# A change to a kernel

A Trainium2 kernel in raw Bass. Each change is traced through the code before it is run; then its result is given, and at the end why.

## The inputs

From the reference program:

~~~python
D_MODEL = 1024
BATCH = 1
SEQ = 256
DEPTH = 2
N_MIXERS = 2
D_FF = 4 * D_MODEL
NORM_EPS = 1e-6
GLA_HEADS = 4
GLA_DK = D_MODEL // 2 // GLA_HEADS
GLA_DV = D_MODEL // GLA_HEADS
GLA_GATE_RANK = 16
GLA_TAU = 16.0
GLA_CHUNK = 64
GLA_IN = 2 * GLA_HEADS * GLA_DK + 2 * D_MODEL + GLA_GATE_RANK
DIFF_HEADS = 8
DIFF_DH = D_MODEL // DIFF_HEADS // 2
DIFF_DV = 2 * DIFF_DH
DIFF_IN = 3 * D_MODEL
ROPE_THETA = 500000.0
ROPE_DIM = DIFF_DH // 4
Q_BLOCK = 128
N_GLA = (DEPTH + 1) // 2
N_DIFF = DEPTH // 2
EPS = 1e-6
BLOCK = 128
RET_HEADS = D_MODEL // 256
RET_DK = 256
RET_DV = 2 * RET_DK
RET_QK = RET_HEADS * RET_DK
RET_V = RET_HEADS * RET_DV
RET_IN = 2 * RET_QK + 2 * RET_V
ROPE_BASE = 10000.0
SB_HEADS = D_MODEL // 64
SB_DH = 64
SB_IN = 3 * SB_HEADS * SB_DH
D_FF_2 = 2816
CONV_W = 3
_drawn_inputs = setup_inputs
def setup_inputs(seed=0):
    out = dict(first_inputs(seed))
    for name, value in second_inputs(seed + 1).items():
        if name != "x":
            out[name + "_2"] = value
    return out
def setup_inputs(seed=0):
    import zlib
    import numpy as np
    out = dict(_drawn_inputs(seed))
    spreads = {}
    factors = {'gla_b_a': 3.28,
     'gla_b_r': 8.0,
     'gla_norm_g': 3.488,
     'diff_subln_g': 3.161,
     'sb_norm_2': 5.107,
     'ffn_norm_2': 3.095,
     'ffn_conv_b_2': 3.135,
     'final_norm_2': 2.82}
    for name, (base, spread) in spreads.items():
        noise = np.random.default_rng([zlib.crc32(name.encode()), seed]).standard_normal(out[name].shape)
        drawn = base * np.exp(spread * noise) if base else spread * noise
        out[name] = __import__('jax').numpy.asarray(drawn.astype(out[name].dtype))
    for name, factor in factors.items():
        out[name] = (out[name] * factor).astype(out[name].dtype)
    return out
~~~

## The kernel

This version passes the check below. Parts that the changes do not touch are left out, as marked.

~~~python
import math
import numpy as np
import concourse.bass as bass
from concourse import mybir
from contextlib import ExitStack
P = 128
T = 256
TT = T // P
D = 1024
KT = D // P
DEPTH = 2
F_MLP = 4 * D
EPS = 1e-6
GH_, GDK, GDV, GCH = 4, 128, 256, 64
GRANK, GTAU = 16, 16.0
DH_, DDH, DDV = 8, 64, 128
ROPE_DIM, ROPE_THETA = 16, 500000.0
# ... lines 18 to 22 left out
NSLOT = 4
CHUNK = 2048
LAMBDA_INIT = 0.8 - 0.6 * math.exp(-0.3)
NEG = -2.0 ** 100
ROUND = 1.5 * 2.0 ** 23
# ... lines 28 to 34 stand in the diff
C_DQ = C_M0 + 2 * UNITS
C_DK, C_DV, C_DO = C_DQ + 4, C_DQ + 8, C_DQ + 12
C_M1 = C_DQ + 16
C_RQ = C_M1 + 2 * UNITS
C_RK, C_RV, C_RG, C_RO = C_RQ + 4, C_RQ + 8, C_RQ + 16, C_RQ + 24
C_F0 = C_RQ + 32
C_SQ = C_F0 + 3 * GROUPS
# ... lines 42 to 44 left out
SH_T, SC_T, SH_C, SC_C, GA_T, GA_C = range(6)
PART_OF = [0, 1, 3, 4, 2, 5]
ROW_GATES = (GA_T, 6 + GA_T, 6 + GA_C)
ADA_PARTS = 6 * DEPTH
ADA_STEPS = ADA_PARTS * KT
ADA_RING = 4
COL_C = 0
COL_ADAB = COL_C + KT
# ... lines 53 to 58 left out
NCOL = COL_CONV + 2 * 2 * FT * (CONV + 1)
# ... lines 60 to 62 left out
S_CAUS = S_SCAN + T
# ... lines 64 to 66 left out
S_INVF = S_NO + P
S_ONE = S_INVF + ROPE_DIM // 2
S_HALF = S_ONE + 1
NSHP = S_HALF + 8
# ... lines 71 to 78 left out
def build(nc, x_d, pos_d, stream_d, ada_d, cols_d, shp_d, retc_d, wa_d, wa2_d, br_d, gng_d, lam_d, sub_d,
# ... lines 80 to 85 left out
    with ctx:
# ... lines 87 to 97 left out
        acc = sb("acc", [P, D])
        ada_offset = nc.sbuf_base
        ada = sb("ada", [P, ADA_RING, D])
        cols = sb("cols", [P, NCOL])
        shp = sb("shp", [P, NSHP])
        mod = sb("mod", [P, ADA_PARTS * KT])
# ... lines 104 to 148 left out
        hid_hi = at("hid_hi", 7168, [2, 2, T], f32r)
        hid_lo = at("hid_lo", 8192, [2, 2, T], f32r)
# ... lines 151 to 185 left out
        ps = ctx.enter_context(nc.psum_tensor("ps", [P, 8, 512], f32))
# ... lines 187 to 193 left out
        ada_more = [sem(f"ada_more{i}") for i in range(ADA_RING)]
        ada_half = sem("ada_half")
        ada_step = sem("ada_step")
        ada_pe = sem("ada_pe")
        srow_done = sem("srow_done")
        ada_mm = sem("ada_mm")
        mod_done = sem("mod_done")
# ... lines 201 to 217 left out
        fc_tr = sem("fc_tr")
        hh_done = sem("hh_done")
        hl_done = sem("hl_done")
# ... lines 221 to 253 left out
        relu_done = sem("relu_done")
        sqh_done = sem("sqh_done")
        hid_done = sem("hid_done")
# ... lines 257 to 264 left out
        dtr_act = sem("dtr_act")
# ... lines 266 to 297 left out
        sq_done = sem("sq_done")
        rqk_done = sem("rqk_done")
        block = ctx.enter_context(nc.Block())
        (TR_N0, TR_GO, TR_N1, TR_N2, TR_DO, TR_N3, TR_N4, TR_RA, TR_RB, TR_N5, TR_N6, TR_N7) = range(12)
# ... lines 302 to 317 left out
        def split_of(stage, t, b):
            return HL_BASE[stage] + 4 * t + b + 1
# ... lines 320 to 323 left out
        def early_slot(s):
            r = s - ADA_RING
            if 0 <= r < 2 * NSLOT:
                return raw[:, r // 2, (r % 2) * D:(r % 2 + 1) * D], early_in[r], 16
            return ada[:, s % ADA_RING, :], ada_in[s % ADA_RING], 16 if s < ADA_RING else 32
        def slot_visit(c):
            return c if isinstance(c, tuple) else (c % NSLOT, c // NSLOT)
# ... lines 331 to 340 stand in the diff
            return (4, 6, 2)[p % 3]
        def bcast(ap, n):
# ... lines 343 to 345 left out
        def _(sp):
            sp.dma_start(cols[:, :], cols_d).then_inc(cols_in, 16)
            for s in range(2 * KT):
                part, k = s % 2, s // 2
                if s >= ADA_RING + 2 * NSLOT:
                    if part:
                        sp.wait_ge(ada_pe, (s - 2 * NSLOT - ADA_RING) // 2 + 1)
                    else:
                        sp.wait_ge(ada_step, s - 2 * NSLOT - ADA_RING + 2)
                if s == 2:
                    sp.dma_start(x[:, :, :], x_d).then_inc(x_in, 16)
                if s == 3:
                    sp.dma_start(shp[:, :], shp_d).then_inc(shp_in, 16)
                first = (part * KT + k) * P
                place, landed, _ = early_slot(s)
                sp.dma_start(place, ada_d[first:first + P, :]).then_inc(landed, 16)
            for c in range(NSLOT):
                sp.wait_ge(ada_step, ADA_RING + 2 * c + 2)
                sp.wait_ge(ada_pe, ADA_RING // 2 + c + 1)
                sp.dma_start(raw[:, c, :], stream_d[c * P:(c + 1) * P, :]).then_inc(raw_in[c], 16)
            with sp.Fori(1, NCHUNK // NSLOT) as i:
                for s in range(NSLOT):
                    sp.wait_ge(lo_done[s], i)
                    sp.dma_start(raw[:, s, :], stream_d[bass.ds((i * NSLOT + s) * P, P), :]).then_inc(raw_in[s], 16)
# ... lines 370 to 378 left out
        def _(pool):
# ... lines 380 to 394 left out
            def ada_load(s):
                pool.wait_ge(ada_step, s - ADA_RING + 1)
                pool.dma_start(ada[:, s % ADA_RING, :], ada_d[s * P:(s + 1) * P, :]).then_inc(ada_more[s % ADA_RING], 16)
# ... lines 398 to 402 left out
            pool.wait_ge(hl_done, 4)
            pool.memset(g_q[:, :, :, :, :], 0.0).then_inc(qzero, 1)
            for s in range(2 * KT + ADA_RING, 5 * KT):
                ada_load(s)
            pool.wait_ge(*y_read(Y_GR, 3))
            gate_bias(0)
            for h in range(GH_):
# ... lines 410 to 423 stand in the diff
                inverse_rms(stat[:, 1, 2 * h:2 * h + 2], stat[:, 0, 2 * h:2 * h + 2], 2, DDV).then_inc(drs, 1)
            for s in range(10 * KT + 6 + ADA_RING, 11 * KT + ADA_RING):
                ada_load(s)
            norm(3)
            gate_bias(2)
            for s in range(11 * KT + ADA_RING, ADA_STEPS):
                ada_load(s)
            pool.wait_ge(ada_step, ADA_STEPS)
            pool.dma_start(retc[:, :], retc_d).then_inc(retc_in, 16)
            pool.wait_ge(ada_mm, ADA_PARTS)
            pool.dma_start(acc[:, :], fg_d).then_inc(fg_in, 16)
            for t in range(TT):
                pool.wait_ge(mean_done, TT * 4 + t + 1)
                pool.tensor_tensor(rstd[:, 4 + 2 * t:6 + 2 * t], ssq[:, 10 + 2 * t:12 + 2 * t],
                                   shp[:, S_HALF:S_HALF + 2], ALU.pow).then_inc(rstd_done, 1)
            pool.dma_start(acc[:, :], fn_d).then_inc(fn_in, 16)
# ... lines 440 to 445 left out
        def _(act):
            ac = Count(act_chain)
            def hi(c):
                if not isinstance(c, tuple) and c >= NCHUNK:
                    return
                s, v = slot_visit(c)
                act.wait_ge(raw_in[s], v * 16 + 16)
                if isinstance(c, tuple) or v:
                    act.wait_ge(used[s], v)
                act.activation(w_hi[:, s, :], raw[:, s, :], ACT.Copy).then_inc(hi_done[s], 1)
            def square(x_count, n, dst=sq_out):
# ... lines 457 to 459 left out
                part = slice(half * 512, (half + 1) * 512)
                act.activation(dst[:, t, part], x[:, t, part], ACT.Square, scale=D ** -0.5,
                               accum_out=ssq[:, 2 * half + t:2 * half + t + 1]).then_inc(ssq_done, 1)
            def square_scaled(n):
                t, half = n // 2, n % 2
                act.wait_ge(xf_done, n + 1)
                part = slice(half * 512, (half + 1) * 512)
                act.activation(sq_fg[t][:, half, :], xn[:, t, part], ACT.Square, scale=D ** -0.5,
                               accum_out=ssq[:, 6 + 2 * half + t:7 + 2 * half + t]).then_inc(ssq_done, 1)
            def norm_tile(stage, t, scale_col, bias_col):
                for b in range(4):
                    if b % 2 == 0:
                        act.wait_ge(tr_done, 4 * stage + 2 * t + b // 2 + 1)
                    for kt in (2 * b, 2 * b + 1):
                        src = ps[:, 4 + 2 * t + kt // 4, (kt % 4) * P:(kt % 4 + 1) * P]
                        last = act.activation(h32[:, kt, t * P:(t + 1) * P], src, ACT.Identity,
                                              bias=bias_col(kt) if bias_col else 0.0, scale=scale_col(kt))
                    last.then_inc(hh_done, 1)
# ... lines 478 to 546 left out
            act.activation(maskr[:, P:4 * P], shp[:, S_CAUS:S_CAUS + 3 * P], ACT.Copy).then_inc(mask_done, 1)
# ... lines 548 to 558 left out
            act.activation(g_t[:, :, :], g_t[:, :, :], ACT.Ln, bias=shp[:, S_ONE:S_ONE + 1]).then_inc(ln_done, 1)
# ... lines 560 to 588 left out
            hi(C_M0)
            hi(C_M0 + 1)
            act.wait_ge(gsc_done, 2)
            boundary(1, X_GLA, TR_N1, lambda kt: gsc[:, KT + kt:KT + kt + 1],
# ... lines 593 to 626 stand in the diff
                     lambda kt: mod[:, (6 + SH_T) * KT + kt:(6 + SH_T) * KT + kt + 1], C_DQ)
            def d_features(dst, n):
                for b in range(4):
                    act.wait_ge(dtr, n + b + 1)
                    act.activation(dst[:, 2 * b:2 * b + 2, :].rearrange("p k t -> p (k t)"), ps[:, 4 + b, :],
                                   ACT.Copy).then_inc(dtr_act, 1)
            for c in range(C_DQ, C_DQ + 3):
# ... lines 634 to 780 left out
        def _(dve):
# ... lines 782 to 785 left out
            def lo(c):
                if not isinstance(c, tuple) and c >= NCHUNK:
                    return
                s, v = slot_visit(c)
                dve.wait_ge(hi_done[s], v + 1)
                dve.tensor_tensor(w_lo[:, s, :], raw[:, s, :], w_hi[:, s, :].bitcast(f32), ALU.subtract)\
                    .then_inc(lo_done[s], 1)
            def add_step(s, k, place, landed, fill, inc=1):
                dve.wait_ge(landed, fill)
                for half, done in ((slice(0, 512), ada_half), (slice(512, D), ada_step)):
                    rows, ck = place[:, half], csil[:, k:k + 1]
                    if k == 0:
                        dve.tensor_scalar(acc[:, half], rows, ck, None, ALU.mult).then_inc(done, inc)
                    else:
                        dve.wait_ge(done, s)
                        dve.scalar_tensor_tensor(acc[:, half], rows, ck, acc[:, half], ALU.mult, ALU.add)\
                            .then_inc(done, inc)
            def steps(first, n):
                for s in range(first, first + n):
                    if s % KT == 0:
                        dve.wait_ge(ada_mm, s // KT)
                    add_step(s, s % KT, ada[:, s % ADA_RING, :], ada_more[s % ADA_RING], 16 * ((s - 2 * KT) // ADA_RING + 1))
            def finish_part(p, bank):
                dve.wait_ge(ada_mm, p + 1)
                dve.tensor_tensor(mod[:, p * KT:(p + 1) * KT], ps[:, bank, 0:KT],
                                  cols[:, COL_ADAB + p * KT:COL_ADAB + (p + 1) * KT], ALU.add).then_inc(mod_done, 1)
# ... lines 812 to 827 left out
            def norm_split(stage):
                for b in range(4):
# ... lines 830 to 833 left out
                    dve.tensor_tensor(h_lo[:, pair, :], h32[:, pair, :], h_hi[:, pair, :].bitcast(f32), ALU.subtract)\
                        .then_inc(hl_done, 1)
            def split_tile(stage, t, first, n):
                for b in range(first, first + n):
                    part = slice(2 * b, 2 * b + 2), slice(t * P, (t + 1) * P)
                    dve.wait_ge(hh_done, split_of(stage, t, b))
                    link(dve.tensor_copy(h_hi[:, *part], h32[:, *part]))
                    dve.tensor_tensor(h_lo[:, *part], h32[:, *part], h_hi[:, *part].bitcast(f32), ALU.subtract)\
                        .then_inc(hl_done, 1)
            def split_stage(stage, dst, src_hi):
                for b in range(4):
                    dve.wait_ge(hh_done, HL_BASE[stage] + b + 1)
                    dve.tensor_tensor(dst[:, 2 * b:2 * b + 2, :].rearrange("p k t -> p (k t)"), ps[:, 4 + b, :],
                                      src_hi[:, 2 * b:2 * b + 2, :].rearrange("p k t -> p (k t)").bitcast(f32),
                                      ALU.subtract).then_inc(hl_done, 1)
            def make_diag(p):
                dve.wait_ge(mod_done, p + 1)
                for kt in range(KT):
                    last = dve.tensor_scalar(diag[:, kt, :], ident, mod[:, p * KT + kt:p * KT + kt + 1], None, ALU.mult)
                last.then_inc(diag_done, 1)
            def row_gate(n):
                dve.wait_ge(ada_mm, ROW_GATES[n] + 1)
                dve.wait_ge(gate_in, 16 * (n + 1))
                for j in range(2):
                    half = slice(j * 512, (j + 1) * 512)
                    last = dve.tensor_tensor(row[:, half], row[:, half], ps[:, 6 + j, :], ALU.subtract)
                last.then_inc(mod_done, 1)
# ... lines 861 to 867 left out
            def add_plain(y, b):
                dve.wait_ge(*y_written(y, b))
                half = slice((b % 2) * 512, (b % 2 + 1) * 512)
                dve.tensor_tensor(x[:, b // 2, half], x[:, b // 2, half], ps[:, b, :], ALU.add).then_inc(x_done, 1)
            def boundary(add, y, k, stage, c0):
                add(y, 0)
                add(y, 1)
                norm_mean(k, 0)
                scale_tile(k, 0)
                add(y, 2)
                split_tile(stage, 0, 0, 3)
                add(y, 3)
                split_tile(stage, 0, 3, 1)
                norm_mean(k, 1)
                scale_tile(k, 1)
                split_tile(stage, 1, 0, 4)
                lo(c0 + 2)
                lo(c0 + 3)
            def early_step(k):
                add_step(2 * k, k, *early_slot(2 * k), 2)
            def angles():
                dve.wait_ge(small_in, 16 * 7)
                link(dve.tensor_copy(stat[:, 0, 0:TT], posi[:, :]))
                for t in range(TT):
                    last = dve.tensor_scalar(ang[:, 0, t, :], shp[:, S_INVF:S_INVF + 8], stat[:, 0, t:t + 1], None,
# ... lines 893 to 922 left out
            dve.tensor_reduce(lamc[:, 0:2], lamp[:, :, :], AX, ALU.add).then_inc(lam_sum, 1)
# ... lines 924 to 994 left out
            for b in range(2):
                dve.wait_ge(sc_mm, b + 1)
                dve.tensor_tensor(g_sm[:, 2 * b:2 * b + 2, :, :].rearrange("p h t k -> p (h t) k"),
                                  ps[:, 4 + b, :].rearrange("p (a k) -> p a k", a=4),
                                  bcast(shp[:, S_GLAM:S_GLAM + P], 4), ALU.mult).then_inc(sm_done, 1)
            def state(h):
# ... lines 1001 to 1008 left out
                dve.scalar_tensor_tensor(st[:, 2, :], st[:, 1, :], el[:, 4 * h + 2:4 * h + 3], kv[2],
                                         ALU.mult, ALU.add).then_inc(st_done, 1)
# ... lines 1011 to 1013 left out
            for b in range(4):
                dve.wait_ge(*y_written(Y_GR, b))
                half = slice((b % 2) * 512, (b % 2 + 1) * 512)
                dve.tensor_tensor(g_r[:, b // 2, half], ps[:, b, :], row[:, half], ALU.add).then_inc(y_dve, 1)
# ... lines 1018 to 1034 left out
            steps(4 * KT + 4, 4)
            lo(C_GO + 4)
            norm_scale(1, SC_C)
            lo(C_GO + 5)
# ... lines 1039 to 1095 stand in the diff
            def rotate(q, done):
                v = q[:, :, :].rearrange("p t (g k) -> p t g k", k=DDH)
                x1, x2 = v[:, :, :, 0:8], v[:, :, :, 8:16]
# ... lines 1099 to 1107 left out
                each(ALU.mult, r[1], a2, sin)
                each(ALU.mult, r[2], a2, cos)
                link(each(ALU.mult, r[3], a1, sin))
# ... lines 1111 to 1140 stand in the diff
                m = d_st[:, r, 0, :].rearrange("p (i t) -> p i t", i=2)
                dve.tensor_reduce(m[:, :, 1], ps[:, b:b + 2, 0:2 * P], AX, ALU.max, negate=True)
                dve.tensor_reduce(m[:, :, 0], ps[:, b:b + 2, 2 * P:3 * P], AX, ALU.max, negate=True).then_inc(ds_max, 1)
            def d_combine(h):
                r, par = h % 3, h % 2
# ... lines 1146 to 1187 left out
            steps(10 * KT + 6, 2)
            lo(C_DO + 4)
            norm_scale(3, 6 + SC_C)
            lo(C_DO + 5)
# ... lines 1192 to 1198 stand in the diff
                t, half = b // 2, slice((b % 2) * 512, (b % 2 + 1) * 512)
                dve.wait_ge(x_done, X_M1 - 3 + b)
                dve.tensor_tensor(xn[:, t, half], x[:, t, half], acc[:, half], ALU.mult).then_inc(xf_done, 1)
            def both_means(t):
                dve.wait_ge(ssq_done, ssq_before(4) + 4 * t + 4)
                link(dve.scalar_tensor_tensor(ssq[:, 10 + 2 * t:11 + 2 * t], ssq[:, t:t + 1], EPS, ssq[:, 2 + t:3 + t],
                                              ALU.add, ALU.add))
                link(dve.scalar_tensor_tensor(ssq[:, 11 + 2 * t:12 + 2 * t], ssq[:, 10 + 2 * t:11 + 2 * t], EPS,
                                              ssq[:, 6 + t:7 + t], ALU.mult, ALU.add))
                dve.tensor_tensor(ssq[:, 11 + 2 * t:12 + 2 * t], ssq[:, 11 + 2 * t:12 + 2 * t], ssq[:, 8 + t:9 + t],
                                  ALU.add).then_inc(mean_done, 1)
# ... lines 1210 to 1229 left out
            for n in range(2 * RH_):
                dst, h = (r_q, n) if n < RH_ else (r_k, n - RH_)
                dve.wait_ge(*((fc_tr, 2 * 2 + n + 1) if n < 2 else multiplied(C_RQ + n)))
# ... lines 1233 to 1271 left out
            def ffn(layer, c0):
                def earlier_taps(g, value):
                    G = GROUPS * layer + g
                    dve.wait_ge(cv_act if value else cg_act, G + 1)
# ... lines 1276 to 1283 left out
                    last.then_inc(cv_dve if value else cg_dve, 1)
                c = c0 + 4
                for g in range(GROUPS):
                    G = GROUPS * layer + g
                    par = g % 2
                    earlier_taps(g, 0)
                    lo(c)
                    earlier_taps(g, 1)
# ... lines 1292 to 1297 stand in the diff
                    lo(c + 1)
                    c += 2
                    if 0 < g < GROUPS - 1:
# ... lines 1301 to 1306 left out
            def s_soft(p):
# ... lines 1308 to 1310 left out
                dve.scalar_tensor_tensor(s_b[:, p % 3, 1, :, :], ps[:, s_bank(p):s_bank(p) + 2, 0:3 * P], 0.0,
                                         s_b[:, p % 3, 0, :, :], ALU.max, ALU.add).then_inc(spm, 1)
# ... lines 1313 to 1338 left out
        def _(pe):
            def chunk_ready(c):
                s, v = slot_visit(c)
                pe.wait_ge(hi_done[s], v + 1)
                pe.wait_ge(lo_done[s], v + 1)
                return s
            def rows(c, lhs_hi, lhs_lo, start, stop, bank_free=None):
                s = chunk_ready(c)
                def step(k, t, n, p):
                    first = start and k == 0 and p == 0
                    if first and bank_free:
                        pe.wait_ge(*bank_free(2 * t + n))
                    lhs = (lhs_hi, lhs_hi, lhs_lo)[p](k, t)
                    w = (w_hi, w_lo, w_hi)[p][:, s, k * D + n * 512:k * D + (n + 1) * 512]
                    return pe.matmul(ps[:, 2 * t + n, :], lhs, w, start=first, stop=stop and k == 1 and p == 2)
                if stop:
                    for t in range(TT):
                        for n in range(2):
                            for k in range(2):
                                for p in range(3):
                                    last = step(k, t, n, p)
                            if 2 * t + n < 3:
                                last.then_inc(y_part, 1)
                else:
                    for k in range(2):
                        for t in range(TT):
                            for p in range(3):
                                for n in range(2):
                                    last = step(k, t, n, p)
                last.then_inc(used[s], 1)
            def last_two(a, b, lhs, ready, between):
                slots = chunk_ready(a), chunk_ready(b)
                for t in range(TT):
                    for n in range(2):
                        for second, s in enumerate(slots):
                            if t == n == 0 and second:
                                pe.wait_ge(*ready)
                            for k in range(2):
                                high, low = lhs(second, k, t)
                                for p in range(3):
                                    w = (w_hi, w_lo, w_hi)[p][:, s, k * D + n * 512:k * D + (n + 1) * 512]
                                    last = pe.matmul(ps[:, 2 * t + n, :], (high, high, low)[p], w, start=False,
                                                     stop=second == k == 1 and p == 2)
                            if t == n == 1 and not second:
                                last.then_inc(used[s], 1)
                                between()
                        if 2 * t + n < 3:
                            last.then_inc(y_part, 1)
                last.then_inc(used[slots[1]], 1)
            def norm_tile(k, t):
                pe.wait_ge(nd_done, TT * k + t + 1)
                for kt in range(KT):
                    last = pe.transpose(ps[:, 4 + 2 * t + kt // 4, (kt % 4) * P:(kt % 4 + 1) * P],
                                        xn[:, t, kt * P:(kt + 1) * P], ident)
                    if kt % 4 == 3:
                        last.then_inc(tr_done, 1)
            def first_two(c0, k, stage, i):
                slots = chunk_ready(c0), chunk_ready(c0 + 1)
                for t in range(TT):
                    for second, s in enumerate(slots):
                        for kt in range(KT):
                            if not second and kt % 2 == 0:
                                pe.wait_ge(hl_done, split_of(stage, t, kt // 2))
# ... lines 1402 to 1408 left out
                            if second and t == 1 and kt == 1:
                                turn(i, 0)
                        last.then_inc(used[s] if t else fc_mm, 1)
            def turn(i, which):
                pe.wait_ge(fc_done, 4 * i + 3 + which)
                for f in range(2):
                    for t in range(TT):
                        last = pe.transpose(ps[:, 4 + which, f * T + t * P:f * T + (t + 1) * P],
# ... lines 1417 to 1436 stand in the diff
                def lhs(second, k, t):
                    kt = 2 * (i0 + second) + k
                    return hb[:, kt, t * P:(t + 1) * P], lb[:, kt, t * P:(t + 1) * P]
                return lhs
            def h_rows(c, i, n, bank_free=None, hb=h_hi, lb=h_lo, fresh=None):
                kt = 2 * (i % 4)
                if fresh is not None:
# ... lines 1444 to 1452 stand in the diff
                        wh, wl = w_hi[:, s, first:first + P], w_lo[:, s, first:first + P]
                        pe.matmul(out, wh, h_hi[:, kt, :], start=kt == 0, stop=False)
                        pe.matmul(out, wh, h_lo[:, kt, :], start=False, stop=False)
                        last = pe.matmul(out, wl, h_hi[:, kt, :], start=False, stop=kt == KT - 1)
                last.then_inc(used[s], 1)
            def transposes(stage, src, ready):
                for b in range(4):
                    pe.wait_ge(*ready(b))
                    if stage == TR_RB:
                        pe.wait_ge(hl_done, HL_BASE[TR_RA] + b + 1)
# ... lines 1463 to 1477 left out
            def sum_part(p, bank):
                pe.wait_ge(ada_step, max(p + 1, 2) * KT)
                if p:
                    pe.wait_ge(mod_done, p)
                for j in range(KT):
                    last = pe.matmul(ps[:, bank, j:j + 1], acc[:, j * P:(j + 1) * P], shp[:, S_ONE:S_ONE + 1],
                                     start=True, stop=True)
                last.then_inc(ada_mm, 1)
            def gate():
# ... lines 1487 to 1491 left out
            def row_gate(n):
                pe.wait_ge(ada_step, (ROW_GATES[n] + 1) * KT)
                for j in range(2):
                    last = pe.matmul(ps[:, 6 + j, :], shp[:, S_NO:S_NO + P], acc[:, j * 512:(j + 1) * 512],
                                     start=True, stop=True)
                last.then_inc(ada_mm, 1)
            pe.wait_ge(csil_done, 1)
            for k in range(KT):
                place, landed, fill = early_slot(2 * k + 1)
# ... lines 1501 to 1552 left out
            pe.wait_ge(mod_done, 4)
# ... lines 1554 to 1560 left out
            def chunk_states(h):
# ... lines 1562 to 1568 left out
                for c, out in enumerate((ps[:, b, 0:GDV], ps[:, b + 1, 0:GDV], ps[:, b, GDV:2 * GDV])):
                    part = slice((c % 2) * GCH, (c % 2 + 1) * GCH)
# ... lines 1571 to 1591 left out
            h_rows(C_GO, 0, 4, fresh=TR_GO)
            h_rows(C_GO + 1, 1, 4, fresh=TR_GO)
            pe.wait_ge(hl_done, HL_BASE[TR_GO + 1])
# ... lines 1595 to 1641 stand in the diff
                        pe.wait_ge(dtr_act, b + 1)
                    for j in range(2):
                        for t in range(TT):
                            kt = 2 * b + j
                            last = pe.transpose(ps[:, 4 + b, j * T + t * P:j * T + (t + 1) * P],
# ... lines 1647 to 1667 stand in the diff
            def d_scores(h):
                if h >= 3:
# ... lines 1670 to 1681 left out
            pe.wait_ge(dtr_act, 8)
# ... lines 1683 to 1685 left out
            for h in range(DH_):
                par = h % 2
# ... lines 1688 to 1700 left out
                pe.matmul(o(1), d_at[:, par, 0:P], v(0), start=True, stop=False)
                pe.matmul(o(1), d_at[:, par, P:2 * P], v(1), start=False, stop=True)
                pe.matmul(o(0), d_at[:, par, 2 * P:3 * P], v(0), start=True, stop=True).then_inc(do_mm, 1)
            transposes(TR_DO, d_o, lambda b: (o_done, GH_ + 2 * b + 2))
            h_rows(C_DO, 0, 4, fresh=TR_DO)
            h_rows(C_DO + 1, 1, 4, fresh=TR_DO)
# ... lines 1707 to 1713 stand in the diff
                    pe.wait_ge(c_dve, N_C_RET + n - 3)
                cols_chunk(C_RQ + n, 4 + n % 4)
                if n == 2:
                    turn(2, 1)
            for i in range(4):
                h_rows(C_RV + i, i, 4)
# ... lines 1720 to 1747 left out
            pe.wait_ge(hl_done, HL_BASE[TR_RA + 1])
# ... lines 1749 to 1757 left out
            pe.wait_ge(hl_done, HL_BASE[TR_RB] + 3)
            last_two(C_RO + 6, C_RO + 7, h_pair(2), (hl_done, HL_BASE[TR_RB + 1]), lambda: norm_tile(5, 0))
            def ffn(layer, c0, stage):
                B = GROUPS * layer
                def up(g, value):
                    if g >= 2:
                        pe.wait_ge(cv_dve if value else cg_dve, B + g - 1)
                    cols_chunk(ffn_chunk(c0, g, value), 4 + 2 * (g % 2) + value)
# ... lines 1766 to 1780 stand in the diff
                done = 2 * UNITS + B + GROUPS
                pe.wait_ge(hid_done, done - 1)
                last_two(ffn_chunk(c0, GROUPS - 2, 2), ffn_chunk(c0, GROUPS - 1, 2), hidden, (hid_done, done),
                         (lambda: norm_tile(6, 0)) if layer == 0 else (lambda: None))
# ... lines 1785 to 1846 left out
def shape_constants():
    shp = np.zeros((P, NSHP), np.float32)
# ... lines 1849 to 1852 left out
    shp[:, S_CAUS:S_CAUS + 2 * P] = np.tile(np.where(c <= r, 0.0, NEG), 2)
# ... lines 1854 to 1872 left out
def stream(inputs):
    def cols(w, first, n):
        w = w[:, first:first + n].reshape(KT, P, n // 256, 256)
        return list(w.transpose(2, 1, 0, 3).reshape(n // 256, P, CHUNK))
    def rows(w, first=0, n=D):
        w = w[:, first:first + n]
        k = w.shape[0] // 256
        return list(w.reshape(k, 2, P, n).transpose(0, 2, 1, 3).reshape(k, P, CHUNK))
    out = []
    g = inputs["gla_w_in"][0]
    hk = GH_ * GDK
# ... lines 1884 to 1893 stand in the diff
    out += mlp(1)
    r = inputs["ret_w_in_2"][0]
    qk = RH_ * RDK
    out += cols(r, 0, qk) + cols(r, qk, qk)
    for n in range(4):
        out += rows(r, 2 * qk + n * D)
    out += rows(inputs["ret_w_out_2"][0])
    def ffn(layer):
# ... lines 1902 to 1910 stand in the diff
    out += ffn(1)
    assert len(out) == NCHUNK
    return np.concatenate(out, axis=0)
def kernel(**inputs):
# ... lines 1915 to 1923 left out
    cols = np.concatenate([per_feature(a[n]) for n in ("c", "ada_b", "norm_g", "ret_norm_2", "ffn_norm_2", "sb_norm_2",
# ... lines 1925 to 1927 left out
    shp, retc = shape_constants()
# ... lines 1929 to 1954 left out
~~~

## The check

Each version is built for the chip and then run in the instruction-level simulator with its race detector on. The run must end, and the outputs must be finite and agree with the reference within bounds. A version can fail by a data race, a semaphore race, a deadlock, NaN or inf, wrong values, a read of memory that it has not written, or a refusal by the build. The simulator fills memory that was never written with NaN and refuses most reads of bytes that still belong to an earlier tile. The race detector takes semaphore waits and drains, with what follows from them, as order. Queue order serves between TensorE's matmuls and transposes, except in the row-tile case below; on another engine it does not order a compute instruction's write after an earlier compute instruction's read, whatever the distance. It also counts as data races, when nothing orders them, two engines on one PSUM bank and 32-partition quadrant, reads included; two matmuls from different row tiles of one tiling mode into one bank and quadrant; and two Pool instructions in which different Q7 cores both read or both write the same 16 partitions, the cores being counted from each operand's start partition. A wait on an engine's compute instruction covers its earlier compute instructions. Most reads of SBUF or PSUM bytes last written under another tensor's name are refused, padding included.

## Change 1, to the kernel above

~~~diff
--- before.py
+++ after.py
@@ -28,7 +28,7 @@
 TURN = (6.28125, 0.0019350051879882812, 3.0199159819e-07)
 PI32 = 3.1415925
 UNITS = F_MLP // 256
-MLP_UNROLL, MLP_BODIES = 4, 3
+ADA_IN_MLP = {u: (2, 3, 3)[(u - 1) % 3] for u in range(1, 13)}
 GROUPS = FT // 2
 C_GV, C_GQ, C_GK, C_GR, C_GO = 0, 4, 6, 8, 12
 C_M0 = 16
@@ -331,10 +331,14 @@
         def multiplied(c):
             s, v = slot_visit(c)
             return used[s], v + 1
+        def mlp_up(c0, u):
+            return c0 + u if u < 2 else c0 + 2 * u - 2
+        def mlp_down(c0, u):
+            return c0 + 2 * u + 3 if u < UNITS - 2 else c0 + UNITS + u
         def ffn_chunk(c0, g, part):
             if part == 2:
-                return c0 + 3 * GROUPS - 1 if g == GROUPS - 1 else ffn_chunk(c0, g + 1, 1) + 1
-            return c0 + (part if g == 0 else 3 * g - 1 + part)
+                return c0 + 3 * GROUPS - (GROUPS - g) if g >= GROUPS - 3 else ffn_chunk(c0, g + 1, 1) + 1
+            return c0 + (part if g == 0 else 3 * g - 1 + part - (g == GROUPS - 1))
         def d_bank(h):
             return (2, 4, 6)[h % 3]
         def s_bank(p):
@@ -410,14 +414,11 @@
                 pool.wait_ge(gsq_done, 2 * h + 2)
                 inverse_rms(stat[:, 1, 2 * h:2 * h + 2], stat[:, 0, 2 * h:2 * h + 2], 2, GDV).then_inc(grs_done, 1)
             norm(1)
-            with pool.Fori(0, MLP_BODIES) as i:
-                for k in range(KT):
-                    pool.wait_ge(ada_step, i * KT + (5 * KT + k - ADA_RING + 1))
-                    pool.dma_start(ada[:, k % ADA_RING, :], ada_d[bass.ds((i * KT + (5 * KT + k)) * P, P), :])\
-                        .then_inc(ada_more[k % ADA_RING], 16)
+            for s in range(5 * KT, 9 * KT + ADA_RING):
+                ada_load(s)
             norm(2)
             gate_bias(1)
-            for s in range(8 * KT, 10 * KT + 6 + ADA_RING):
+            for s in range(9 * KT + ADA_RING, 10 * KT + 6 + ADA_RING):
                 ada_load(s)
             for h in range(DH_):
                 pool.wait_ge(do_act, h + 1)
@@ -593,34 +594,24 @@
                      lambda kt: mod[:, SH_C * KT + kt:SH_C * KT + kt + 1], C_M0, 0, ACT.Relu)
             def mlp(layer, c0):
                 B = UNITS * layer
-                def unit(u, par, later, landed):
-                    act.wait_ge(*landed)
-                    if later:
-                        act.wait_ge(hid_done, u - 1)
+                for u in range(UNITS):
+                    par = u % 2
+                    act.wait_ge(*((fc_tr, 2 * layer + u + 1) if u < 2 else multiplied(mlp_up(c0, u))))
+                    if u >= 2:
+                        act.wait_ge(hid_done, B + u - 1)
                     act.activation(m_r[:, par, :], ps[:, 4 + par, :], ACT.Relu).then_inc(relu_done, 1)
-                    act.wait_ge(relu_done, u + 1)
+                    if u >= 2:
+                        hi(mlp_up(c0, u) + 4)
+                        act.wait_ge(*multiplied(mlp_down(c0, u - 2)))
+                    act.wait_ge(relu_done, B + u + 1)
                     act.activation(hid_hi[:, par, :, :].rearrange("p f t -> p (f t)"), m_r[:, par, :], ACT.Square)\
                         .then_inc(sqh_done, 1)
-                unit(B, 0, False, (fc_tr, 2 * layer + 1))
-                unit(B + 1, 1, False, (fc_tr, 2 * layer + 2))
-                hi(c0 + 4)
-                hi(c0 + 5)
-                hi(c0 + 6)
-                with act.Fori(0, MLP_BODIES) as it:
-                    for j in range(MLP_UNROLL):
-                        c = c0 + 3 + 2 * j
-                        unit(it * MLP_UNROLL + (B + 2 + j), j % 2, True, multiplied((c % NSLOT, it * 2 + c // NSLOT)))
-                        for c in (c + 4, c + 5):
-                            hi((c % NSLOT, it * 2 + c // NSLOT))
-                c = c0 + 7 + 2 * MLP_UNROLL * MLP_BODIES
-                for i in range(2 + MLP_UNROLL * MLP_BODIES, UNITS):
-                    unit(B + i, i % 2, True, multiplied(c - 4))
-                    if layer == 0 and i == UNITS - 1:
+                    if layer == 0 and u == UNITS - 1:
                         gate_row()
-                    hi(c)
-                    if i < UNITS - 1:
-                        hi(c + 1)
-                    c += 2
+                    if u < 2:
+                        hi(c0 + 4 + u)
+                    elif u < UNITS - 1:
+                        hi(mlp_up(c0, u) + 5)
             mlp(0, C_M0)
             act.wait_ge(gsc_done, 3)
             boundary(2, X_M0, TR_N2, lambda kt: gsc[:, 2 * KT + kt:2 * KT + kt + 1],
@@ -1039,57 +1030,37 @@
             row_gate(0)
             dve.wait_ge(mod_done, GA_T + 1)
             boundary(add_gated, Y_GOUT, 1, TR_N1, C_M0)
-            def mlp(layer, c0, with_ada):
+            def mlp(layer, c0):
                 B = UNITS * layer
-                def unit(u, par):
-                    dve.wait_ge(relu_done, u + 1)
+                part = 5
+                for u in range(UNITS):
+                    par = u % 2
+                    dve.wait_ge(relu_done, B + u + 1)
                     dve.tensor_tensor(m_sq[:, par, :], m_r[:, par, :], m_r[:, par, :], ALU.mult).then_inc(sq_done, 1)
-                    dve.wait_ge(sq_done, u + 1)
-                    dve.wait_ge(sqh_done, u + 1)
+                    if u >= 2:
+                        lo(mlp_up(c0, u) + 4)
+                    dve.wait_ge(sq_done, B + u + 1)
+                    dve.wait_ge(sqh_done, B + u + 1)
                     dve.tensor_tensor(hid_lo[:, par, :, :].rearrange("p f t -> p (f t)"), m_sq[:, par, :],
                                       hid_hi[:, par, :, :].rearrange("p f t -> p (f t)").bitcast(f32), ALU.subtract)\
                         .then_inc(hid_done, 1)
-                unit(B, 0)
-                if layer == 1:
-                    steps(11 * KT, 2)
-                unit(B + 1, 1)
-                lo(c0 + 4)
-                lo(c0 + 5)
-                if layer == 1:
-                    steps(11 * KT + 2, 3)
-                lo(c0 + 6)
-                if layer == 1:
-                    steps(11 * KT + 5, 3)
-                with dve.Fori(0, MLP_BODIES) as it:
-                    for j in range(MLP_UNROLL):
-                        unit(it * MLP_UNROLL + (B + 2 + j), j % 2)
-                        for q in range(2):
-                            c = c0 + 7 + 2 * j + q
-                            lo((c % NSLOT, it * 2 + c // NSLOT))
-                            if with_ada and j < 2:
-                                for k in (4 * j + 2 * q, 4 * j + 2 * q + 1):
-                                    if k == 0:
-                                        dve.wait_ge(ada_mm, it + 5)
-                                    add_step(it * KT + (5 * KT + k), k, ada[:, k % ADA_RING, :],
-                                             ada_more[k % ADA_RING],
-                                             it * 32 + 16 * ((3 * KT + k) // ADA_RING + 1))
-                    if with_ada:
-                        dve.wait_ge(ada_mm, it + 6)
-                        dve.tensor_tensor(mod[:, bass.ds(it * KT + 5 * KT, KT)], ps[:, 6, 0:KT],
-                                          cols[:, bass.ds(it * KT + (COL_ADAB + 5 * KT), KT)], ALU.add)\
-                            .then_inc(mod_done, 1)
-                c = c0 + 7 + 2 * MLP_UNROLL * MLP_BODIES
-                if layer == 0:
-                    make_diag(GA_C)
-                for i in range(2 + MLP_UNROLL * MLP_BODIES, UNITS):
-                    unit(B + i, i % 2)
-                    if layer == 1 and i == UNITS - 2:
+                    if u < 2:
+                        lo(c0 + 4 + u)
+                    elif u < UNITS - 1:
+                        lo(mlp_up(c0, u) + 5)
+                    if layer == 0 and u in ADA_IN_MLP:
+                        if u > 1 and u % 3 == 1:
+                            finish_part(part, 6)
+                            part = part + 1
+                        steps(part * KT + (0, 2, 5)[(u - 1) % 3], ADA_IN_MLP[u])
+                    if layer == 0 and u == 13:
+                        finish_part(part, 6)
+                        make_diag(GA_C)
+                    if layer == 1 and 3 <= u < 7:
+                        steps(11 * KT + 2 * (u - 3), 2)
+                    if layer == 1 and u == UNITS - 2:
                         row_gate(2)
-                    lo(c)
-                    if i < UNITS - 1:
-                        lo(c + 1)
-                    c += 2
-            mlp(0, C_M0, True)
+            mlp(0, C_M0)
             norm_scale(2, 6 + SC_T)
             dve.wait_ge(gate_done, 1)
             boundary(add_gated, Y_M0, 2, TR_N2, C_DQ)
@@ -1111,30 +1082,24 @@
                 each(ALU.subtract, a1, r[0], r[1])
                 each(ALU.add, a2, r[2], r[3]).then_inc(done, 1)
                 dve.wait_ge(done, 1)
-            for e in range(3):
+            for e in range(4):
                 lo(C_DQ + e + 4)
-                steps(8 * KT + 2 * e, 2)
-            lo(C_DQ + 7)
-            steps(8 * KT + 6, 2)
+                steps(9 * KT + 2 * e, 2)
             dve.wait_ge(rope_done, 1)
             dve.wait_ge(*(y_read(Y_DQ, 3)))
             rotate(d_q, rope_q)
             for e in range(4):
                 lo(C_DK + e + 4)
                 if e == 1:
-                    finish_part(8, 4)
-                    steps(9 * KT, 4)
+                    finish_part(9, 4)
+                    steps(10 * KT, 2)
                 if e > 1:
-                    steps(9 * KT + 2 * e, 2)
+                    steps(10 * KT + 2 * e - 2, 2)
             dve.wait_ge(*(y_read(Y_DK, 3)))
             rotate(d_k, rope_k)
             for e in range(4):
                 if e < 3:
                     lo(C_DV + e + 4)
-                if e == 0:
-                    finish_part(9, 4)
-                if e < 2:
-                    steps(10 * KT + 3 * e, 3)
             def d_maxima(h):
                 dve.wait_ge(ds_mm, h + 1)
                 b, r = d_bank(h), h % 3
@@ -1192,7 +1157,7 @@
             row_gate(1)
             dve.wait_ge(mod_done, 6 + GA_T + 1)
             boundary(add_gated, Y_DOUT, 3, TR_N3, C_M1)
-            mlp(1, C_M1, False)
+            mlp(1, C_M1)
             dve.wait_ge(mod_done, 6 + GA_C + 1)
             def add_final(b):
                 add_gated(Y_M1, b)
@@ -1292,6 +1257,8 @@
                     dve.wait_ge(cv_dve, G + 1)
                     dve.wait_ge(fsilu, G + 1)
                     link(dve.tensor_tensor(f_p[:, par, :, :], f_cv[:, par, 0, :, :], f_cv[:, par, 1, :, :], ALU.mult))
+                    if g >= 2:
+                        dve.wait_ge(*multiplied(ffn_chunk(c0, g - 2, 2)))
                     link(dve.tensor_copy(hid_hi[:, par, :, :], f_p[:, par, :, :]))
                     dve.tensor_tensor(hid_lo[:, par, :, :], f_p[:, par, :, :], hid_hi[:, par, :, :].bitcast(f32),
                                       ALU.subtract).then_inc(hid_done, 1)
@@ -1417,20 +1384,20 @@
                                             fc[:, which, t, f * P:(f + 1) * P], ident)
                 last.then_inc(fc_tr, 1)
             def first_rows(a, k, stage):
-                slots = chunk_ready(a), chunk_ready(a + 1)
+                slots = [chunk_ready(a + i) for i in range(4)]
                 for t in range(TT):
-                    for second, s in enumerate(slots):
-                        pe.wait_ge(hl_done, split_of(stage, t, second))
+                    for i, s in enumerate(slots):
+                        pe.wait_ge(hl_done, split_of(stage, t, i))
                         for kk in range(2):
-                            kt = 2 * second + kk
+                            kt = 2 * i + kk
                             high, low = h_hi[:, kt, t * P:(t + 1) * P], h_lo[:, kt, t * P:(t + 1) * P]
                             for p in range(3):
                                 for n in range(2):
                                     w = (w_hi, w_lo, w_hi)[p][:, s, kk * D + n * 512:kk * D + (n + 1) * 512]
                                     last = pe.matmul(ps[:, 2 * t + n, :], (high, high, low)[p], w,
-                                                     start=kt == p == 0, stop=False)
-                            if second and t == kk == 0:
-                                norm_tile(k, 1)
+                                                     start=kt == p == 0, stop=kt == KT - 1 and p == 2)
+                        if i == 1 and t == 0:
+                            norm_tile(k, 1)
                         if t:
                             last.then_inc(used[s], 1)
             def h_pair(i0, hb=h_hi, lb=h_lo):
@@ -1444,9 +1411,11 @@
                     pe.wait_ge(hl_done, HL_BASE[fresh] + (4 if fresh in NORM_STAGES else 0) + i % 4 + 1)
                 rows(c, lambda k, t: hb[:, kt + k, t * P:(t + 1) * P], lambda k, t: lb[:, kt + k, t * P:(t + 1) * P],
                      i == 0, i == n - 1, bank_free)
-            def cols_chunk(c, bank):
+            def cols_chunk(c, bank, between=None):
                 s = chunk_ready(c)
                 for f in range(2):
+                    if f and between:
+                        between()
                     out = ps[:, bank, f * T:(f + 1) * T]
                     for kt in range(KT):
                         first = kt * T + f * P
@@ -1595,47 +1564,32 @@
             pe.wait_ge(mod_done, GA_T)
             row_gate(0)
             last_two(C_GO + 2, C_GO + 3, h_pair(2), (hl_done, HL_BASE[TR_GO + 1]), lambda: norm_tile(1, 0))
-            def mlp(layer, c0, with_ada, stage):
+            def mlp(layer, c0, stage):
                 B = UNITS * layer
-                def up(u, par, c):
-                    pe.wait_ge(relu_done, u - 1)
-                    cols_chunk(c, 4 + par)
-                def down(u, par, c, start, stop):
-                    pe.wait_ge(hid_done, u + 1)
-                    rows(c, lambda k, t: hid_hi[:, par, k, t * P:(t + 1) * P],
-                         lambda k, t: hid_lo[:, par, k, t * P:(t + 1) * P], start, stop)
+                def down(u):
+                    par = u % 2
+                    pe.wait_ge(hid_done, B + u + 1)
+                    rows(mlp_down(c0, u), lambda k, t: hid_hi[:, par, k, t * P:(t + 1) * P],
+                         lambda k, t: hid_lo[:, par, k, t * P:(t + 1) * P], u == 0, False)
                 first_two(c0, 1 + 2 * layer, stage, layer)
-                down(B, 0, c0 + 2, True, False)
-                turn(layer, 1)
-                with pe.Fori(0, MLP_BODIES) as it:
-                    for j in range(MLP_UNROLL):
-                        u = it * MLP_UNROLL + (B + 2 + j)
-                        c = c0 + 3 + 2 * j
-                        up(u, j % 2, (c % NSLOT, it * 2 + c // NSLOT))
-                        if with_ada and j == MLP_UNROLL - 1:
-                            pe.wait_ge(ada_step, it * KT + 6 * KT)
-                            pe.wait_ge(mod_done, it + 5)
-                            for k in range(KT):
-                                last = pe.matmul(ps[:, 6, k:k + 1], acc[:, k * P:(k + 1) * P],
-                                                 shp[:, S_ONE:S_ONE + 1], start=True, stop=True)
-                            last.then_inc(ada_mm, 1)
-                        down(u + (-1), (j + 1) % 2, ((c + 1) % NSLOT, it * 2 + (c + 1) // NSLOT), False, False)
-                c = c0 + 3 + 2 * MLP_UNROLL * MLP_BODIES
-                for i in range(2 + MLP_UNROLL * MLP_BODIES, UNITS):
-                    up(B + i, i % 2, c)
-                    if layer == 0 and i == UNITS - 1:
+                for u in range(2, UNITS):
+                    if layer == 0 and u >= 5 and u % 3 == 2:
+                        sum_part(u // 3 + 4, 6)
+                    if layer == 1 and u == UNITS - 2:
+                        row_gate(2)
+                    pe.wait_ge(relu_done, B + u - 1)
+                    cols_chunk(mlp_up(c0, u), 4 + u % 2, (lambda: turn(layer, 1)) if u == 2 else None)
+                    if layer == 0 and u == UNITS - 1:
+                        pe.wait_ge(mod_done, 9)
                         gate()
-                    if layer == 1 and i == UNITS - 2:
-                        row_gate(2)
-                    if i < UNITS - 1:
-                        down(B + i - 1, (i - 1) % 2, c + 1, False, False)
-                    c += 2
+                    down(u - 2)
                 def hidden(second, k, t):
                     par = (UNITS + second) % 2
                     return hid_hi[:, par, k, t * P:(t + 1) * P], hid_lo[:, par, k, t * P:(t + 1) * P]
                 pe.wait_ge(hid_done, B + UNITS - 1)
-                last_two(c - 1, c, hidden, (hid_done, B + UNITS), lambda: norm_tile(2 + 2 * layer, 0))
-            mlp(0, C_M0, True, TR_N1)
+                last_two(mlp_down(c0, UNITS - 2), mlp_down(c0, UNITS - 1), hidden, (hid_done, B + UNITS),
+                         lambda: norm_tile(2 + 2 * layer, 0))
+            mlp(0, C_M0, TR_N1)
             def d_transposes(src, n):
                 for b in range(4):
                     if n:
@@ -1647,21 +1601,16 @@
                                                 src[:, t, kt * P:(kt + 1) * P], ident)
                     last.then_inc(dtr, 1)
             first_rows(C_DQ, 2, TR_N2)
-            for i in range(2, 4):
-                h_rows(C_DQ + i, i, 4, fresh=TR_N2)
             for i in range(4):
                 h_rows(C_DK + i, i, 4, lambda b: y_read(Y_DQ, b))
                 if i == 1:
-                    sum_part(8, 4)
+                    sum_part(9, 4)
             pe.wait_ge(rope_q, 1)
-            pe.wait_ge(mod_done, 9)
+            pe.wait_ge(mod_done, 10)
             d_transposes(d_q, 0)
             h_rows(C_DV, 0, 4, lambda b: y_read(Y_DK, b))
-            pe.wait_ge(dtr_act, 1)
-            sum_part(9, 4)
             h_rows(C_DV + 1, 1, 4)
             pe.wait_ge(rope_k, 1)
-            pe.wait_ge(mod_done, 10)
             d_transposes(d_k, 4)
             h_rows(C_DV + 2, 2, 4)
             h_rows(C_DV + 3, 3, 4)
@@ -1707,7 +1656,7 @@
             pe.wait_ge(hl_done, HL_BASE[TR_DO + 1])
             row_gate(1)
             last_two(C_DO + 2, C_DO + 3, h_pair(2), (hl_done, HL_BASE[TR_DO + 1]), lambda: norm_tile(3, 0))
-            mlp(1, C_M1, False, TR_N3)
+            mlp(1, C_M1, TR_N3)
             first_two(C_RQ, 4, TR_N4, 2)
             for n in range(2, 2 * RH_):
                 if n >= 4:
@@ -1766,15 +1715,16 @@
                 def down(g):
                     pe.wait_ge(hid_done, 2 * UNITS + B + g + 1)
                     rows(ffn_chunk(c0, g, 2), lambda k, t: hid_hi[:, g % 2, k, t * P:(t + 1) * P],
-                         lambda k, t: hid_lo[:, g % 2, k, t * P:(t + 1) * P], g == 0, g == GROUPS - 1)
+                         lambda k, t: hid_lo[:, g % 2, k, t * P:(t + 1) * P], g == 0, False)
                 first_two(c0, 5 + 2 * layer, stage, 3 + 2 * layer)
                 for g in range(1, GROUPS):
                     up(g, 0)
                     if g == 1:
                         turn(3 + 2 * layer, 1)
                     up(g, 1)
-                    if g < GROUPS - 1:
+                    if g < GROUPS - 2:
                         down(g - 1)
+                down(GROUPS - 3)
                 def hidden(second, k, t):
                     par = (GROUPS + second) % 2
                     return hid_hi[:, par, k, t * P:(t + 1) * P], hid_lo[:, par, k, t * P:(t + 1) * P]
@@ -1884,10 +1834,10 @@
     out += rows(g, 2 * hk) + cols(g, 0, hk) + cols(g, hk, hk) + rows(g, 2 * hk + D) + rows(inputs["gla_w_o"][0])
     def mlp(layer):
         up, down = cols(inputs["mlp_w1"][layer], 0, F_MLP), rows(inputs["mlp_w2"][layer])
-        res = [up[0]]
-        for i in range(1, UNITS):
-            res += [up[i], down[i - 1]]
-        return res + [down[-1]]
+        res = up[:2]
+        for i in range(2, UNITS):
+            res += [up[i], down[i - 2]]
+        return res + down[-2:]
     out += mlp(0)
     d = inputs["diff_w_in"][0]
     out += rows(d, 0) + rows(d, D) + rows(d, 2 * D) + rows(inputs["diff_w_o"][0])
@@ -1902,9 +1852,11 @@
         w = inputs["ffn_w_up_2"][layer]
         gate, value, down = cols(w, 0, F_FFN), cols(w, F_FFN, F_FFN), rows(inputs["ffn_w_down_2"][layer])
         res = [gate[0], value[0]]
-        for i in range(1, GROUPS):
+        for i in range(1, GROUPS - 2):
             res += [gate[i], value[i], down[i - 1]]
-        return res + [down[-1]]
+        for i in range(GROUPS - 2, GROUPS):
+            res += [gate[i], value[i]]
+        return res + down[-3:]
     out += ffn(0)
     s = inputs["sb_w_in_2"][0]
     out += cols(s, 0, D) + cols(s, D, D) + rows(s, 2 * D) + rows(inputs["sb_w_out_2"][0])
~~~

### Trace

1. Hunks in order.
- Constants: `ADA_IN_MLP` replaces the loop constants.
- Chunk maps: `mlp_up` and `mlp_down` are new; `ffn_chunk` is changed.
- Pool: ada loads 40..75, then `norm(2)`, then the rest.
- ACT `mlp`: unrolled; touches m_r, hid_hi, raw/w_hi slots and `relu_done`, `sqh_done`, `hi_done`.
- DVE `mlp`: unrolled, with ada steps; touches m_sq, hid_lo, w_lo, acc, mod and bank 6.
- DVE diff section: parts shift to 9 and 10.
- DVE `ffn`: a wait before hid_hi.
- PE `first_rows`: four chunks. `cols_chunk`: gains `between`. `mlp`: down lags by two; bank 6 sums move. DQ/DK/DV section: sums change. `ffn`: down(8) comes after up(10).
- `stream`: orders changed to match.

2. MLP stream against its maps, UNITS = 4096/256 = 16. The stream gives up0, up1, then (up_i, down_{i-2}) for i = 2..15, then down14, down15.
- `mlp_up(2)` = c0+2, `mlp_up(9)` = c0+16, `mlp_up(15)` = c0+28.
- `mlp_down(0)` = c0+3, `mlp_down(13)` = c0+29, `mlp_down(14)` = c0+30, `mlp_down(15)` = c0+31.
All agree, and PE consumes 0, 1, 2, 3, ..., 28, 29, then 30 and 31 in `last_two`, which is stream order.

3. FFN stream, GROUPS = 11. Gate9 is at 2+24 = 26 and the map gives 3*9-1 = 26. Gate10 is at 28 and the map gives 30-1-1 = 28. Down7 is at 25, which is value8 (24) plus 1. Down8 to down10 are at 30, 31, 32, from 33-(11-g). Agreement throughout.

4. Does up(10) before down(8) let DVE overwrite hid_hi parity 0 early? `if g >= 2: dve.wait_ge(*multiplied(ffn_chunk(c0, g - 2, 2)))` stands before the copy, and hid_lo follows it. At g=10 the wait needs chunk 30 ready, and `lo(c)` at g=9 converts 30. PE down(8) needs only group 8's `hid_done`. No cycle on DVE's side; ACT's ffn lines are left out.

5. MLP buffers. Could ACT's Square at u overwrite hid_hi while down(u-2) reads it? `act.wait_ge(*multiplied(mlp_down(c0, u - 2)))` precedes it. For u=2 that is c0+3, converted in the preceding boundary. DVE's hid_lo waits `sqh_done`, which comes after that same wait. m_r is covered by `hid_done, B + u - 1`. Bank 4+par is refilled only after `relu_done, B + u - 1`.

6. `turn(layer, 1)` now sits between the f halves of up2. Up2 writes bank 4 after unit 0's relu, and the turn writes bank 5. Would a pending first_two result in bank 4 be lost? `turn(i, 0)` already transposes into bank 4 while the second t=1 group is still open, after `fc_done` 4i+3, so that group cannot be using bank 4. Unit 1 then receives its `fc_tr`; unit 2 follows.

7. Ada steps in MLP 0. u=1: 40,41; u=2: 42..44; u=3: 45..47. At u=4, `finish_part(5, 6)` needs `ada_mm` 6, from PE's `sum_part(5, 6)` ahead of up5. PE gets there after down(2), needing `hid_done` B+3, already given. Part 8: u=10..12 run 64..71. PE sums it before up14, and DVE finishes it at u=13 after hid 13. PE's `mod_done` 9 wait before `gate()` is then met. Pool's `ada_load(75)` waits for `ada_step` 72, reached. Each acc overwrite at k=0 follows the `ada_mm` wait in `steps`.

8. Which chunks are converted during MLP 0? The removed DVE code did `lo(c0 + 4)`, 5, 6, then at unit i the indices 2i+3 and 2i+4, with `if i < UNITS - 1` guarding the second. i=14 gave 31 and 32; i=15 gave 33. Coverage was 4..33. The following `boundary` has `lo(c0 + 2)` and `lo(c0 + 3)` with c0 = C_DQ = C_M0+32, which are 34 and 35. The sequence was complete.

9. The new code by hand. u=0: `lo(c0 + 4 + u)` is 4; u=1: 5. u=2: `lo(mlp_up(c0, u) + 4)` is 6 and `lo(mlp_up(c0, u) + 5)` is 7. u=8: 18 and 19. u=14: 30 and 31. u=15: first call 32; the second sits under `elif u < UNITS - 1`, so 33 is skipped. Coverage is 4..32. ACT has the same form: `hi(mlp_up(c0, u) + 4)` reaches 32, and `elif u < UNITS - 1` drops 33.

10. Is C_M0+33 = C_DQ+1 converted elsewhere? After `mlp(0, C_M0)` DVE runs `norm_scale(2, 6 + SC_T)`, a `gate_done` wait and `boundary(..., C_DQ)`, whose printed body converts only C_DQ+2 and C_DQ+3. Then the loop does `lo(C_DQ + e + 4)`, from C_DQ+4. Entry to MLP 0 did have both `hi(C_M0)` and `hi(C_M0 + 1)`, and `lo(C_GO + 4)`, `lo(C_GO + 5)`; the exit has no counterpart. ACT's boundary body and the helpers `norm_scale`, `norm_mean` and `add_gated` are left out. The unchanged helpers served a passing sequence that had already converted 33, so another conversion inside them would have been a duplicate.

11. The consequence in numbers. C_M0 = 16, so the chunk is 49: slot 1, visit 12. Slot 1 has been converted for chunks 1, 5, ..., 45, twelve times. PE's `first_rows` calls `chunk_ready(a + i)` for four chunks first, and for i=1 waits `hi_done[1]` and `lo_done[1]` >= 13. Both stay at 12. SP's next slot 1 load (visit 13) waits `lo_done[1]` >= 13, so chunk 53 never lands. ACT's `hi(C_DQ + 5)`, wherever it stands, waits `raw_in[1]` for 14*16 = 224, which never arrives, and DVE's `lo(C_DQ + 5)` waits for `hi_done[1]` >= 14. PE, SP, ACT and DVE have no way on.

12. Could a later lo or hi release PE? Only another conversion of slot 1 could raise the count, and that needs the load which needs the missing one. The Trainium skill, in its page on debugging hangs, lists an unsatisfiable set of semaphore waits as a usual kernel-level hang; this is one.

13. Remaining places, briefly. `cols_chunk` with `between` keeps bank 4's f=0 half complete before f=1's start. The part 9 and 10 sums and the four-chunk `first_rows` products lie after the stuck wait. MLP 1 has the same gap at C_RQ+1.

14. Weighing. The MLP buffers and bank 6 close with explicit waits and the maps agree. The missing conversion of C_DQ+1 is certain on every schedule and is met at `first_rows(C_DQ, 2, TR_N2)`, right after MLP 0. No race was found ahead of it. The forecast is a hang, with PE waiting for slot 1's thirteenth conversion; the remaining doubt is in the left-out helper lines.

Verdict before the run: it deadlocks (chance of passing: 6 in 100).

### Result

The version deadlocked.

~~~text
DeadlockException: Deadlock detected!
simulate(): machine quiescent with 24 timeline(s) still parked — deadlock:
  core 0 I-13465: parked on SemWait { wait: SyncWait { sync_type: semaphore, id: 109, ant_name: Some("lo_done1"), wait_mode: sem_ge_reg, wait_value: None, wait_reg: Some("SP_SP___fori_150_i_snap_153") }, receive_overhead_ns: 0 }
  core 0 I-2961: parked on SemWait { wait: SyncWait { sync_type: semaphore, id: 156, ant_name: Some("hh_done"), wait_mode: sem_ge_imm, wait_value: Some(21), wait_reg: None }, receive_overhead_ns: 7 }
  core 0 I-371: parked on SemWait { wait: SyncWait { sync_type: semaphore, id: 133, ant_name: Some("ada_step"), wait_mode: sem_ge_imm, wait_value: Some(73), wait_reg: None }, receive_overhead_ns: 8 }
  core 0 I-6650: parked on SemWait { wait: SyncWait { sync_type: semaphore, id: 105, ant_name: Some("hi_done1"), wait_mode: sem_ge_imm, wait_value: Some(13), wait_reg: None }, receive_overhead_ns: 12 }
[cut]
~~~

## Trying a fix

Steps 9 to 11 found the first fault: PE's wait for `hi_done1` 13 is chunk 49, which both `elif u < UNITS - 1` guards skip, as they skip C_RQ+1. The `hh_done` 21 line is likely DVE's, in `split_tile(stage, 1, 0, 4)`, and uncovers a circle: `first_rows` waits for all four chunks before `norm_tile(k, 1)`, yet DVE reaches `lo(c0 + 2)` only after that split, which needs those transposes. So each chunk must be awaited just before its products. The removed `h_rows(C_DQ + 3, 3, 4)` also gave three `y_part` increments that `first_rows` omits; every later count would fall short. Converting in the units keeps the new stream order. The message is cut after four waits.

~~~diff
--- before.py
+++ after.py
@@ -611,5 +611,5 @@
                     if u < 2:
                         hi(c0 + 4 + u)
-                    elif u < UNITS - 1:
+                    else:
                         hi(mlp_up(c0, u) + 5)
             mlp(0, C_M0)
@@ -1047,5 +1047,5 @@
                     if u < 2:
                         lo(c0 + 4 + u)
-                    elif u < UNITS - 1:
+                    else:
                         lo(mlp_up(c0, u) + 5)
                     if layer == 0 and u in ADA_IN_MLP:
@@ -1385,7 +1385,7 @@
                 last.then_inc(fc_tr, 1)
             def first_rows(a, k, stage):
-                slots = [chunk_ready(a + i) for i in range(4)]
                 for t in range(TT):
-                    for i, s in enumerate(slots):
+                    for i in range(4):
+                        s = chunk_ready(a + i)
                         pe.wait_ge(hl_done, split_of(stage, t, i))
                         for kk in range(2):
@@ -1397,4 +1397,6 @@
                                     last = pe.matmul(ps[:, 2 * t + n, :], (high, high, low)[p], w,
                                                      start=kt == p == 0, stop=kt == KT - 1 and p == 2)
+                                    if kt == KT - 1 and p == 2 and 2 * t + n < 3:
+                                        last.then_inc(y_part, 1)
                         if i == 1 and t == 0:
                             norm_tile(k, 1)
~~~

At u=15 chunk 33 of either MLP is converted after down(13) frees its slot. PE transposes tile 1 before it asks for C_DQ+2, so DVE reaches that conversion. `y_part` regains its three increments, each on a bank's last matmul; the fourth bank's last matmul carries only `used`. The left-out waits and the later FFN, which this run never reached, may still hide a fault, but the printed counts agree. Chance of passing: 77 in 100.

The patched version passed the check.

The pass bears out the patch as a whole, in the simulator and not on a chip. It cures the fault, keeping the two-unit lag and the four-chunk `first_rows`; it gives up only the wait for all four chunks at the front. No hunk ran alone: the `y_part` one rests on left-out readers. The call that the try shortens is the pass i = 3 of the removed `h_rows(C_DQ + i, i, 4, fresh=TR_N2)`. The try's "must" is too strict: the circle is open as soon as the waits for `C_DQ + 2` and `C_DQ + 3` stand after `norm_tile(k, 1)`, and a wait just before each chunk's products is one way to place them there.

## Why change 1 failed

The deciding rule comes from the code: a wait is met only by increments that are issued. Before the change, the unguarded `hi(c)` and `lo(c)` of the MLP's last trip converted c0+33, and the guard dropped only c0+34, which DVE's `boundary` converts. After it the unguarded pair converts c0+32, and the guard drops c0+33, which nothing else converts. The second fault's rule: a consumer must not wait at the front for work that needs something it issues later. The old `first_rows` waited for two chunks only. A chip would hang too.

The trace in hindsight. Steps 8 to 11 decided the verdict, and their coverage count holds. Step 11 quotes the four `chunk_ready` calls but misses that they alone close a cycle with `lo(c0 + 2)`; DVE therefore likely stopped before the `lo(C_DQ + 5)` that the step gives it, and ACT likely stopped at its `tr_done` wait for tile 1 rather than at `hi(C_DQ + 5)`. Step 10 rested on left-out helpers; the parked wait shows that none had converted the chunk before the stop. Step 13 passes over `first_rows` as lying after the stuck wait, and so misses that it does not make the three `y_part` increments of the `h_rows` pass that it replaces. Its second gap, C_RQ+1 in MLP 1, follows from the same `elif`; it was not reached in the failing version, and it is absent from the patched version. Step 4 relies on left-out ffn lines, and step 6 on the unseen `fc_done` order.

To carry over. When a software-pipelined chunk stream is reordered, list the chunks that each converter covers through the last trip and into the next stage. When a consumer's readiness waits are gathered at the front, check that no producer of those chunks needs something the consumer issues later.
